# A change to a kernel

A Trainium2 kernel in Tile for eight cores. Each change is traced through the code before it is run; then its result is given, and at the end why.

## The inputs

From the reference program:

~~~python
D_MODEL = 1024
BATCH = 1
SEQ = 512
DEPTH = 1
HEAD_DIM = 64
RWKV_HEADS = 8
RWKV_WIDTH = RWKV_HEADS * HEAD_DIM
ATT_Q_HEADS = 8
ATT_KV_HEADS = 2
ATT_GROUP = ATT_Q_HEADS // ATT_KV_HEADS
ATT_WIDTH = ATT_Q_HEADS * HEAD_DIM
KV_WIDTH = ATT_KV_HEADS * HEAD_DIM
WINDOW = 128
BLOCK = 128
DECAY_LORA = 32
ICLR_LORA = 32
GATE_LORA = 96
D_FF = 2816
N_BRANCH = 2
RMS_EPS = 1e-6
GN_EPS = 64e-5
RWKV_COLS = 3 * RWKV_WIDTH + DECAY_LORA + ICLR_LORA + GATE_LORA
ATT_COLS = ATT_WIDTH + 2 * KV_WIDTH
GATE_COLS = N_BRANCH * D_MODEL
IN_COLS = RWKV_COLS + ATT_COLS + GATE_COLS
kernel_name = "rwkv7_swa_sink_macaron_hybrid"
_first_inputs = setup_float32
_narrow_inputs = setup_float32
~~~

The reference program's inputs, by name, type and shape, before any split over the cores:

~~~text
x: bfloat16 [1, 512, 1024]
ffn1_norm: bfloat16 [1, 1024]
ffn1_w_gate: bfloat16 [1, 1024, 2816]
ffn1_w_up: bfloat16 [1, 1024, 2816]
ffn1_w_down: bfloat16 [1, 2816, 1024]
mix_norm: bfloat16 [1, 1024]
w_in: bfloat16 [1, 1024, 4512]
rwkv_mu: bfloat16 [1, 1696]
rwkv_w0: bfloat16 [1, 512]
rwkv_w_lora_up: bfloat16 [1, 32, 512]
rwkv_a0: bfloat16 [1, 512]
rwkv_a_lora_up: bfloat16 [1, 32, 512]
rwkv_g_lora_up: bfloat16 [1, 96, 512]
rwkv_k_k: bfloat16 [1, 512]
rwkv_k_a: bfloat16 [1, 512]
rwkv_r_k: bfloat16 [1, 8, 64]
rwkv_ln_w: bfloat16 [1, 512]
rwkv_ln_b: bfloat16 [1, 512]
attn_q_norm: bfloat16 [1, 64]
attn_k_norm: bfloat16 [1, 64]
attn_sinks: bfloat16 [1, 8]
w_branch_rwkv: bfloat16 [1, 512, 1024]
w_branch_attn: bfloat16 [1, 512, 1024]
w_out: bfloat16 [1, 1024, 1024]
ffn2_norm: bfloat16 [1, 1024]
ffn2_w_gate: bfloat16 [1, 1024, 2816]
ffn2_w_up: bfloat16 [1, 1024, 2816]
ffn2_w_down: bfloat16 [1, 2816, 1024]
final_norm: bfloat16 [1, 1024]
~~~

## The kernel

This version passes the check below. Parts that the changes do not touch are left out, as marked.

~~~python
import contextlib
from concourse import mybir, bass
RG = [list(range(8))]
BF = mybir.dt.bfloat16
F32 = mybir.dt.float32
U16 = mybir.dt.uint16
ACT = mybir.ActivationFunctionType
OP = mybir.AluOpType
AX = mybir.AxisListType
EXP_SET = "exp_and_others"
D, T, FF, NW = 1024, 512, 352, 800
MT = [(0, 128), (128, 128), (256, 96)]
def input_shard_spec():
    s = ("core_a", "core_b", "hbm")
    spec = {}
    for f in ("ffn1", "ffn2"):
        spec[f + "_w_gate"] = (None, None, s)
        spec[f + "_w_up"] = (None, None, s)
        spec[f + "_w_down"] = (None, s, None)
    for n in ("rwkv_w0", "rwkv_a0", "rwkv_k_k", "rwkv_k_a", "rwkv_ln_w", "rwkv_ln_b", "attn_sinks"):
        spec[n] = (None, s)
    spec["rwkv_r_k"] = (None, s, None)
    for n in ("rwkv_w_lora_up", "rwkv_a_lora_up", "rwkv_g_lora_up"):
        spec[n] = (None, None, s)
    return spec
def kernel(tc, ins, outs):
    nc = tc.nc
    mm = nc.tensor.matmul
    act = nc.scalar.activation
    V, G = nc.vector, nc.gpsimd
    with tc.sbuf_pool(name="sb", bufs=1) as sb, tc.sbuf_pool(name="tmp", bufs=2) as tp, tc.psum_pool(
        name="psb", bufs=6
    ) as ppb, tc.psum_pool(name="psa", bufs=2) as ppa:
        def bank(name, dt=F32, tag="b"):
            pool = ppb if tag == "b" else ppa
            return pool.tile([128, 512] if dt == F32 else [128, 1024], dt, name=name, tag=tag)
        def late(inst, after):
            tc.add_manual_dep(
                inst.ins, after.ins.name,
                mybir.DependencyInfo(mybir.DependencyClass.Sync, mybir.DependencyReason.DATA), reason="late",
            )
        def const_mask(name, shape, dt, steps):
            t = sb.tile(shape, dt, name=name)
            G.memset(t[:], 1.0)
            for pat, cop, base, cm in steps:
                G.affine_select(
                    out=t[:], in_=t[:], pattern=pat, compare_op=cop, fill=0.0, base=base, channel_multiplier=cm
                )
            return t
        ident = const_mask("ident", [128, 128], BF, [([[-1, 128]], OP.is_equal, 0, 1)])
        ones = sb.tile([128, 128], BF, name="ones")
        V.memset(ones[:], 1.0)
        onew = sb.tile([128, 512], BF, name="onew", tag="f2a")
        V.memset(onew[:], 1.0)
        onef = sb.tile([128, 128], F32, name="onef")
        V.memset(onef[:], 1.0)
        dcol = sb.tile([128, 1], BF, name="dcol")
        V.memset(dcol[:], 1.0 / D)
        avg = sb.tile([128, 1], F32, name="avg")
        V.memset(avg[:], 1.0 / 128)
        mhalf = sb.tile([128, 8], F32, name="mhalf")
        V.memset(mhalf[:], -0.5)
        identf = sb.tile([128, 128], F32, name="identf")
        V.tensor_copy(identf[:], ident[:])
        pid = nc.sync.partition_id()
        gpar = nc.gpsimd.snap(nc.gpsimd.partition_id() % 2)
        xt = [sb.tile([128, D], BF, name=f"x{i}", tag=f"x{i}") for i in range(4)]
        for i in range(4):
            nc.sync.dma_start(xt[i][:], ins["x"][0, i * 128 : (i + 1) * 128, :])
        w = {}
        def load_ffn(f, after=None):
            ds = []
            for nm in ("gate", "up"):
                t = sb.tile([128, 8, FF], BF, name=f"{f}{nm}", tag=f"w{nm}")
                src = ins[f"{f}_w_{nm}"][0].rearrange("(k p) f -> p k f", p=128)
                ds.append(nc.sync.dma_start(t[:, 0:4, :], src[:, 0:4, :]))
                ds.append(nc.sync.dma_start(t[:, 4:8, :], src[:, 4:8, :]))
                w[f + nm] = t
            t = sb.tile([128, 3, D], BF, name=f"{f}down", tag="wdown")
            ds.append(nc.sync.dma_start(t[:, 0:2, :], ins[f"{f}_w_down"][0, 0:256, :].rearrange("(k p) d -> p k d", p=128)))
            ds.append(nc.sync.dma_start(t[0:96, 2, :], ins[f"{f}_w_down"][0, 256:352, :]))
            w[f + "down"] = t
            if after is not None:
                for d in ds:
                    late(d, after)
        rows = sb.tile([32, 128], BF, name="rows")
        V.memset(rows[:], 0.0)
        nc.scalar.dma_start(rows[0:8, :], ins["ffn1_norm"][0].rearrange("(k p) -> k p", p=128))
        load_ffn("ffn1")
        for j, n in ((1, "mix_norm"), (2, "ffn2_norm")):
            nc.sync.dma_start(rows[j * 8 : j * 8 + 8, :], ins[n][0].rearrange("(k p) -> k p", p=128))
        nc.sync.dma_start(rows[24:25, 0:64], ins["rwkv_mu"][0:1, 1536:1600])
        nc.sync.dma_start(rows[25:26, 0:96], ins["rwkv_mu"][0:1, 1600:1696])
        nc.sync.dma_start(rows[26:27, 0:64], ins["attn_q_norm"][0:1, :])
        nc.sync.dma_start(rows[27:28, 0:64], ins["attn_k_norm"][0:1, :])
        xo = sb.tile([64, D], BF, name="xo")
        nc.sync.dma_start(xo[:], ins["x"][0, bass.ds(pid * 64, 64), :])
        win = sb.tile([128, 8, NW], BF, name="win")
        wsrc = ins["w_in"][0].rearrange("(k p) c -> p k c", p=128)
        nc.sync.dma_start(win[:, :, 192:352], wsrc[:, :, 1536:1696])
        for j in range(3):
            nc.sync.dma_start(win[:, :, j * 64 : j * 64 + 64], wsrc[:, :, bass.ds(pid * 64 + j * 512, 64)])
        brow = sb.tile([1, 768], BF, name="brow")
        for j in range(3):
            nc.sync.dma_start(brow[:, j * 64 : j * 64 + 64], ins["rwkv_mu"][0:1, bass.ds(pid * 64 + j * 512, 64)])
        for j, n in enumerate(("rwkv_k_k", "rwkv_k_a")):
            nc.sync.dma_start(brow[:, 192 + j * 64 : 256 + j * 64], ins[n][0:1, :])
        nc.sync.dma_start(brow[:, 320:384], ins["rwkv_r_k"][0])
        nc.sync.dma_start(brow[:, 384:448], ins["attn_q_norm"][0:1, :])
        nc.sync.dma_start(brow[:, 448:512], ins["attn_k_norm"][0:1, :])
        nc.sync.dma_start(brow[:, 512:576], ins["rwkv_ln_w"][0:1, :])
        nc.sync.dma_start(brow[:, 576:640], ins["rwkv_ln_b"][0:1, :])
        nc.sync.dma_start(brow[:, 640:641], ins["attn_sinks"][0:1, :])
        wza = sb.tile([65, 128], BF, name="wza")
        V.memset(wza[:], 0.0)
        nc.sync.dma_start(wza[0:32, 0:64], ins["rwkv_w_lora_up"][0])
        nc.sync.dma_start(wza[32:64, 64:128], ins["rwkv_a_lora_up"][0])
        nc.sync.dma_start(wza[64:65, 0:64], ins["rwkv_w0"][0:1, :])
        nc.sync.dma_start(wza[64:65, 64:128], ins["rwkv_a0"][0:1, :])
        wgl = sb.tile([96, 64], BF, name="wgl")
        nc.sync.dma_start(wgl[:], ins["rwkv_g_lora_up"][0])
        nc.sync.dma_start(win[:, :, 352:416], wsrc[:, :, bass.ds(pid * 64 + 1696, 64)])
        kvh = nc.sync.snap(pid // 4)
        nc.sync.dma_start(win[:, :, 416:480], wsrc[:, :, bass.ds(kvh * 64 + 2208, 64)])
        nc.sync.dma_start(win[:, :, 480:544], wsrc[:, :, bass.ds(kvh * 64 + 2336, 64)])
        for j in range(2):
            nc.sync.dma_start(
                win[:, :, 544 + j * 128 : 672 + j * 128], wsrc[:, :, bass.ds(pid * 128 + 2464 + j * 1024, 128)]
            )
        frow = sb.tile([1, D], BF, name="frow")
        nc.sync.dma_start(frow[:], ins["final_norm"][0:1, :])
        up_i = const_mask("up_i", [128, 128], BF, [([[1, 128]], OP.is_ge, 0, -1)])
        up_s = const_mask("up_s", [128, 128], BF, [([[1, 128]], OP.is_gt, 0, -1)])
        lo_s = const_mask("lo_s", [128, 128], BF, [([[-1, 128]], OP.is_gt, 0, 1)])
        esh = const_mask("esh", [128, 128], BF, [([[0, 128]], OP.is_ge, -127, 1), ([[-1, 128]], OP.is_ge, 0, 0)])
        dsh = const_mask("dsh", [128, 128], BF, [([[-1, 128]], OP.is_equal, 1, 1)])
        G.tensor_tensor(dsh[:], dsh[:], ident[:], OP.subtract)
        amask = sb.tile([128, 2, 256], BF, name="amask")
        G.memset(amask[:], 0.0)
        G.memset(amask[:, 1, 0:128], -1e30)
        for j in range(2):
            G.affine_select(out=amask[:, j, :], in_=amask[:, j, :], pattern=[[1, 256]], compare_op=OP.is_gt, fill=-1e30, base=0, channel_multiplier=-1)
            G.affine_select(out=amask[:, j, :], in_=amask[:, j, :], pattern=[[-1, 256]], compare_op=OP.is_ge, fill=-1e30, base=128, channel_multiplier=1)
        sel = sb.tile([128, 4, 64], BF, name="sel")
        G.memset(sel[:], 0.0)
        vb, qvb = (sb.tile([128, 4, 128], BF, name=n) for n in ("vb", "qvb"))
        gl = sb.tile([128, 4, 128], F32, name="gl")
        yg = sb.tile([128, 4, 128], BF, name="yg")
        for t in (vb, qvb, gl):
            G.memset(t[:], 0.0)
        pw_out = {}
        for n in ("LakT", "AT0", "A0", "MrbT", "MrkT"):
            pw_out[n] = sb.tile([128, 4, 128], BF, name=n)
            G.memset(pw_out[n][:], 0.0)
        def bc(ap, n=4):
            return ap.unsqueeze(1).to_broadcast([ap.shape[0], n, ap.shape[1]])
        E_ = mybir.EngineType
        order = tc.manual_schedule(engines={E_.PE, E_.Activation, E_.DVE, E_.Pool})
        order.__enter__()
        selb = sb.tile([128, 16], F32, name="selb")
        V.tensor_reduce(selb[:], ident[:].rearrange("p (r q) -> p q r", r=8), AX.X, OP.add)
        for i in range(4):
            V.tensor_copy(sel[:, i, i * 16 : i * 16 + 16], selb[:])
        pairm = sb.tile([128, 2, 64], F32, name="pairm")
        for h in range(2):
            V.tensor_tensor(pairm[:, h, :], identf[:, 0:64], identf[:, 64:128], OP.add)
        def warm(src, n):
            wu = bank("wu", tag="a")
            for _ in range(n):
                n_ = src.shape[-1]
                mm(wu[:, 0:n_], lhsT=ident[:], rhs=src, start=True, stop=True, skip_group_check=True)
        wu0 = bank("wu0", tag="a")
        for _ in range(8):
            mm(wu0[:], lhsT=ones[:], rhs=onew[:], start=True, stop=True, skip_group_check=True)
        cols = sb.tile([128, 32], F32, name="cols")
        rt_ps = bank("rt_ps", BF, "a")
        nc.tensor.transpose(rt_ps[:, 0:8], rows[0:8, :], ident[0:8, 0:8])
        V.tensor_copy(cols[:, 0:8], rt_ps[:, 0:8])
        nc.scalar.preload_act_table_set("silu_and_others")
        ss1 = sb.tile([128, 4], F32, name="ss1")
        xps = [bank(f"xps{k}", BF) for k in range(4)]
        for i in range(4):
            junk = tp.tile([128, D], BF, name="junk", tag="j2")
            act(junk[:], xt[i][:], ACT.Square, accum_out=ss1[:, i : i + 1])
            for k in range(8):
                nc.tensor.transpose(
                    xps[k // 2][:, (k % 2) * 512 + i * 128 : (k % 2) * 512 + i * 128 + 128],
                    xt[i][:, k * 128 : k * 128 + 128],
                    ident[:],
                )
        rs1 = sb.tile([128, 4], F32, name="rs1")
        V.tensor_scalar(ss1[:], ss1[:], 1.0 / D, 1e-6, OP.mult, OP.add)
        G.tensor_tensor(rs1[:], ss1[:], mhalf[:, 0:4], OP.pow)
        xn = [sb.tile([128, 4, T], BF, name=f"xn{h}", tag=f"xe{h}") for h in range(2)]
        for k in range(8):
            src = xps[k // 2][:, (k % 2) * 512 : (k % 2) * 512 + 512]
            if k % 2 == 1:
                act(xn[k // 4][:, k % 4, :], src, ACT.Copy, scale=cols[:, k : k + 1])
            else:
                V.tensor_scalar(xn[k // 4][:, k % 4, :], src, cols[:, k : k + 1], None, OP.mult)
        rb1 = sb.tile([128, T], F32, name="rb1")
        def make_rb1():
            dg1 = sb.tile([128, 4, 128], F32, name="dg1", tag="f2a")
            prb = bank("prb", tag="a")
            for i in range(4):
                V.tensor_scalar(dg1[:, i, :], identf[:], rs1[:, i : i + 1], None, OP.mult)
                mm(prb[:, i * 128 : i * 128 + 128], lhsT=onef[:], rhs=dg1[:, i, :], start=(i == 0), stop=(i == 3))
            act(rb1[:], prb[:], ACT.Copy)
        hs_last = [None]
        def ffn(f, rhs, rb, recv, cc, first=None, khalf=False, after_silu=None):
            ps_, hs, sgs = {}, [], []
            for mi in range(3):
                ps_["gate", mi] = bank(f"pgate{mi}")
            for ks in (range(4), range(4, 8)) if khalf else ():
                for mi, (m0, mn) in enumerate(MT):
                    for k in ks:
# ... lines 217 to 220 left out
            for nm in ("gate", "up"):
                for mi, (m0, mn) in enumerate(MT):
# ... lines 223 to 231 left out
                    if nm == "gate":
                        tg = sb.tile([128, T], F32, name="tg", tag=f"ft{mi}")
# ... lines 234 to 239 left out
                    else:
                        h = sb.tile([128, T], BF, name=f"ffh{mi}")
# ... lines 242 to 248 left out
            for q in range(4):
                part = sb.tile([128, 4, 256], BF, name=f"part{q}")
                pds_ = [bank("pd") for a in range(2)]
                def down(a, mis):
                    for ii in range(2):
                        i = 2 * a + ii
                        for mi in mis:
                            m0, mn = MT[mi]
                            mm(
                                pds_[a][:, ii * 256 : ii * 256 + 256], lhsT=hs[mi][0:mn, i * 128 : i * 128 + 128],
                                rhs=w[f + "down"][0:mn, mi, q * 256 : q * 256 + 256],
                                start=(mi == 0 and ii == 0), stop=True, skip_group_check=True,
                            )
                def evac(a):
                    dst = part[:, 2 * a : 2 * a + 2, :].rearrange("p i d -> p (i d)")
                    if a == 0:
                        V.tensor_copy(dst, pds_[a][:])
                    else:
                        act(dst, pds_[a][:], ACT.Copy)
                if q == 0:
# ... lines 269 to 272 left out
                    evac(1)
                else:
                    for a in range(2):
                        down(a, range(3))
                        evac(a)
                inc = cc.remote_dma_broadcast_einops(
                    recv[q][:].rearrange("p i d -> p (i d)"), part[:].rearrange("p i d -> p (i d)"),
                    remote_sem=cc.sems[q], rearrange="R (S q) F -> S (R q) F",
                )
                cc.wait_inc(cc.sems[q], inc, acquire=[recv[q][:]])
        def new_recv(n):
            return [sb.tile([128, 4, 256], BF, name=f"recv{n}{q}", tag=f"recv{q}") for q in range(4)]
        def new_every(n):
            return (
                [sb.tile([128, T, 4], BF, name=f"ev{n}{h}", tag=f"ev{h}" if n == 1 else f"xe{h}") for h in range(2)],
                sb.tile([128, 8, 64], F32, name=f"rbn{n}"),
            )
# ... lines 290 to 292 left out
        c1 = c1s.enter_context(
            tc.collective(replica_groups=RG, shared_outs=[t[:] for t in (*recv, *ev1, rbm)], sems=7)
        )
        ffn("ffn1", lambda k: xn[k // 4][:, k % 4, :], rb1, recv, c1, make_rb1, after_silu=lambda: nc.scalar.preload_act_table_set(EXP_SET))
# ... lines 297 to 299 left out
        icol = sb.tile([128, 2], F32, name="icol")
# ... lines 301 to 308 left out
        def send_half(cc, s0, ps, half, gcol, ev, sq):
            pv = ps[half][:, 0:256].rearrange("p (k t) -> p k t", k=4)
            hb = sb.tile([128, 64, 4], BF, name=f"hb{half}")
# ... lines 312 to 314 left out
            )
            inc = cc.remote_dma_broadcast_einops(
                ev[half][:].rearrange("p (r t) k -> p r (t k)", r=8), hb[:].rearrange("p t k -> p (t k)"),
                remote_sem=cc.sems[s0 + half], repeat="R p f -> S p R f",
            )
            cc.wait_inc(cc.sems[s0 + half], inc, acquire=[ev[half][:]])
            hb_last[0] = hb
            act(sq[:, half * 4 : half * 4 + 4, :], pv, ACT.Square)
        def send_rstd(cc, s0, sq, rb, mid, pre=None):
# ... lines 324 to 328 left out
            rs = sb.tile([64, 1], F32, name="rs")
            V.tensor_scalar(rs[:], pm[0:64, 0:1], 1e-6, None, OP.add)
            G.tensor_tensor(rs[:], rs[:], mhalf[0:64, 0:1], OP.pow)
            dg = sb.tile([64, 64], F32, name="dg")
            V.tensor_scalar(dg[:], identf[0:64, 0:64], rs[:], None, OP.mult)
            pr_ = bank("prb2", tag="a" if cc is c1 else "b")
            mm(pr_[:, 0:64], lhsT=onef[0:64, :], rhs=dg[:], start=True, stop=True)
            mid()
            rl = sb.tile([128, 64], F32, name="rl")
            V.tensor_copy(rl[:], pr_[:, 0:64])
            inc = cc.remote_dma_broadcast_einops(
                rb[:], rl[:], remote_sem=cc.sems[s0 + 2], repeat="R p f -> S p R f"
            )
            cc.wait_inc(cc.sems[s0 + 2], inc, acquire=[rb[:]])
        pb1 = bank("pb1", tag="b")
        mm(pb1[:], lhsT=ones[0:1, :], rhs=brow[:, 0:512], start=True, stop=True)
        bcv = sb.tile([128, 512], BF, name="bcv")
# ... lines 346 to 348 left out
        bcl = sb.tile([128, 129], F32, name="bcl")
        act(bcl[:], pb2[:, 0:129], ACT.Copy)
        MU, KK, KA, RK, QN, KN = (bcv[:, a:b] for a, b in ((0, 192), (192, 256), (256, 320), (320, 384), (384, 448), (448, 512)))
        fnb = sb.tile([128, 512], BF, name="fnb")
# ... lines 353 to 359 left out
        x1f = sb.tile([128, 512], F32, name="x1f")
        sq1 = sb.tile([128, 8, 64], BF, name="sq", tag="sq")
        def sum_shard(q):
            for e in range(2):
                o = ps1[q // 2][:, (2 * q + e) % 4 * 64 : (2 * q + e) % 4 * 64 + 64]
                for i in range(4):
                    mm(o, lhsT=recv[q][:, i, e * 128 : e * 128 + 128], rhs=sel[:, i, :], start=False, stop=True, skip_group_check=True)
        def htok(k, i):
            return ev1[k // 4][:, i * 128 : i * 128 + 128, k % 4]
        def hall(k):
            return ev1[k // 4][:, :, k % 4]
        def t4(name, dt=BF):
            return sb.tile([128, 4, 64], dt, name=name)
        def b4(ap):
            return ap.unsqueeze(2).to_broadcast([128, 4, 64])
        def flat(t):
            return t[:].rearrange("p a b -> p (a b)")
        def gate_mm(p, j, ks):
            for k in ks:
                mm(p[:], lhsT=win[:, k, 544 + j * 128 : 672 + j * 128], rhs=hall(k), start=(k == 0), stop=(k == 7))
        def pl1_mm(ks):
            for k in ks:
                mm(pl1[0:64, :], lhsT=win[:, k, 192:256], rhs=hall(k), start=(k == 0), stop=(k == 7))
        def prk_mm(j, ks, iis=(0, 1)):
            for ii in iis:
                for k in ks:
                    mm(
                        prk[j][:, ii * 192 : ii * 192 + 192], lhsT=htok(k, 2 * j + ii), rhs=win[:, k, 0:192],
                        start=(k == 0 and ii == 0), stop=True, skip_group_check=True,
                    )
        shp1 = sb.tile([64, T + 1], F32, name="shp1")
        lt = sb.tile([65, T], BF, name="lt")
# ... lines 392 to 402 left out
        def first_half():
            pl1_mm(range(2, 4))
        def before():
            warm(win[:, 0, 0:512], 3)
            pl1_mm(range(2))
        send_rstd(c1, 4, sq1, rbm, first_half, before)
        c1s.close()
        snk8 = sb.tile([128, 1], F32, name="snk8")
        V.tensor_scalar(snk8[:], bcl[:, 128:129], 8.0, None, OP.mult)
        qkn = sb.tile([64, 1], F32, name="qkn")
# ... lines 413 to 415 left out
        gsrc = sb.tile([128, 2, 8, 64], BF, name="gsrc", tag="frow")
        gall = [sb.tile([128, 8, 64], BF, name=f"gall{j}") for j in range(2)]
        yAll = sb.tile([128, 8, 64], BF, name="yAll")
        yRll = sb.tile([128, 8, 64], BF, name="yRll")
        ev2, rb2 = new_every(2)
        ycc = contextlib.ExitStack()
        cy = ycc.enter_context(
            tc.collective(
                replica_groups=RG, shared_outs=[gall[0][:], gall[1][:], yAll[:], yRll[:], ev2[0][:], ev2[1][:], rb2[:]], sems=7
            )
        )
        def a2a(n, dst, src):
            inc = cy.remote_dma_broadcast_einops(dst, src, remote_sem=cy.sems[n], rearrange="R P S F -> S P R F")
            cy.wait_inc(cy.sems[n], inc, acquire=[dst])
        rbf = rbm[:].rearrange("p r t -> p (r t)")
        rt = sb.tile([128, 4], F32, name="rt")
        sho1 = sb.tile([64, T], F32, name="sho1", tag="x0")
        pm_ = sb.tile([128, 4, 192], BF, name="pmu", tag="brow")
        rkv = sb.tile([128, 4, 192], F32, name="rkv")
        def prk_src(i):
            return prk[i // 2][:, (i % 2) * 192 : (i % 2) * 192 + 192]
# ... lines 437 to 448 left out
        rtq = sb.tile([128, 4], F32, name="rtq")
        pqk = [None, None]
        def qk_mm(j, iis=(0, 1)):
            if 0 in iis:
                pqk[j] = bank(f"pqk{j}", tag="a")
            for ii in iis:
                for k in range(8):
                    mm(
                        pqk[j][:, ii * 192 : ii * 192 + 192], lhsT=htok(k, 2 * j + ii), rhs=win[:, k, 352:544],
                        start=(k == 0), stop=(k == 7),
                    )
        shp2 = sb.tile([96, T + 1], F32, name="shp2")
        sho2 = sb.tile([96, T], F32, name="sho2", tag="x2")
# ... lines 462 to 469 left out
        for j in range(2):
# ... lines 471 to 473 left out
            if j == 0:
                mm(pd_[:, 192:384], lhsT=esh[:], rhs=pm_[:, 0, :], start=False, stop=True)
            else:
                mm(pd_[:, 0:384], lhsT=esh[:], rhs=pm_[:, 1:3, :].rearrange("p a b -> p (a b)"), start=False, stop=True)
        th = sb.tile([128, 4, 128], F32, name="th", tag="f2a")
# ... lines 479 to 482 left out
        CW = -0.5 * 0.6065306597126334
# ... lines 484 to 504 left out
        E2 = sb.tile([128, 2, 4, 64], BF, name="E2")
# ... lines 506 to 512 left out
        kss = sb.tile([128, 4], F32, name="kss")
# ... lines 514 to 518 left out
        kin = sb.tile([128, 4], F32, name="kin")
        TR1 = sb.tile([128, 4, 128], BF, name="TR1")
        TR2 = sb.tile([128, 4, 192], BF, name="TR2")
# ... lines 522 to 524 left out
        qkv = sb.tile([128, 4, 192], F32, name="qkv")
        qsq = sb.tile([128, 4, 128], F32, name="qsq", tag="part2")
        qf = sb.tile([128, 4, 2], F32, name="qf")
        def qk_raw(j):
            act(qsq[:, 2 * j : 2 * j + 2, :], pqk[j][:, 0:384].rearrange("p (a b) -> p a b", a=2)[:, :, 0:128], ACT.Square)
            act(qkv[:, 2 * j : 2 * j + 2, :].rearrange("p a b -> p (a b)"), pqk[j][:, 0:384], ACT.Copy)
        Er = t4("Er")
        act(flat(Er), pc2[:, 0:256], ACT.Exp)
        Pc = sb.tile([64, 2, 64], F32, name="Pc")
# ... lines 534 to 548 left out
        dP = sb.tile([64, 2, 64], F32, name="dP")
# ... lines 550 to 557 left out
        vm = sb.tile([128, 4], F32, name="vm")
# ... lines 559 to 563 left out
        Ts = [
            sb.tile([128, 4, 128], BF, name=f"T{j}", **({"tag": "x1"} if j == 0 else {})) for j in range(3)
# ... lines 566 to 577 left out
        bon = sb.tile([128, 4], F32, name="bon")
# ... lines 579 to 581 left out
        def pair_mm(lhs, rhs, sl):
            p = bank("pw")
            for i in range(4):
                mm(p[:, i * 128 : i * 128 + 128], lhsT=lhs[sl, i, :], rhs=rhs[sl, i, :], start=True, stop=True)
            return p
        def pair_mask(p, mask, name):
            o = pw_out[name]
            V.copy_predicated(o[:], bc(mask[:].bitcast(U16)), p[:].rearrange("p (a b) -> p a b", a=4))
            return o
# ... lines 591 to 594 left out
        AT = pair_mask(pAT, up_s, "AT0")
        A = pair_mask(pA0, lo_s, "A0")
# ... lines 597 to 601 left out
        gths = [sb.tile([128, T], F32, name=f"gth{j}", tag=f"ft{j}") for j in range(2)]
        X = sb.tile([128, 4, 128], BF, name="X")
# ... lines 604 to 609 left out
        def cp(eng, o, i):
            if eng == "a":
                act(o, i, ACT.Copy)
            else:
                V.tensor_copy(o, i)
        qkT = sb.tile([64, 2, T], BF, name="qkT", tag="x3")
        pqt = [None, None]
        def qk_transpose(c, src):
            pqt[c] = bank("pqt", BF, "a")
            for i in range(4):
                nc.tensor.transpose(pqt[c][0:64, i * 128 : i * 128 + 128], src[:, i, :], ident[:])
        def qk_evac(c):
            if c == 0:
                act(qkT[:, 0, :], pqt[0][0:64, 0:512], ACT.Copy, scale=qkn[:])
            else:
                act(qkT[:, 1, :], pqt[1][0:64, 0:512], ACT.Copy)
        pscs = [None, None]
        def scores(j, iis=(0, 1)):
            if 0 in iis:
                pscs[j] = bank("psc", tag="a")
            psc = pscs[j]
            for ii in iis:
                i = 2 * j + ii
                mm(psc[:, ii * 256 : ii * 256 + 256], lhsT=ident[:], rhs=amask[:, int(i == 0), :], start=(ii == 0), stop=True, skip_group_check=True)
                c0 = 128 if i == 0 else 0
                mm(
                    psc[:, ii * 256 + c0 : ii * 256 + 256], lhsT=qkT[:, 0, i * 128 : i * 128 + 128],
                    rhs=qkT[:, 1, i * 128 - 128 + c0 : i * 128 + 128], start=False, stop=True, skip_group_check=True,
                )
        mx = sb.tile([128, 4], F32, name="mx")
        nmx = sb.tile([128, 4], F32, name="nmx")
        pr = sb.tile([128, 4, 256], BF, name="pr", tag="xo")
        den = sb.tile([128, 4], F32, name="den")
        esk = sb.tile([128, 4], F32, name="esk")
        def row_max(j, iis=(0, 1)):
            for ii in iis:
                i = 2 * j + ii
                V.tensor_reduce(mx[:, i : i + 1], pscs[j][:, ii * 256 : ii * 256 + 256], AX.X, OP.max)
            if 1 in iis:
                js = slice(2 * j, 2 * j + 2)
                V.tensor_scalar(nmx[:, js], mx[:, js], snk8[:], -0.125, OP.max, OP.mult)
        def exps(j, iis=(0, 1)):
            for i in (2 * j + ii for ii in iis):
                act(pr[:, i, :], pscs[j][:, i % 2 * 256 : i % 2 * 256 + 256], ACT.Exp, bias=nmx[:, i : i + 1], scale=0.125, accum_out=den[:, i : i + 1])
        def probs():
            act(esk[:], nmx[:], ACT.Exp, bias=bcl[:, 128:129])
            V.tensor_tensor(den[:], den[:], esk[:], OP.add)
            V.reciprocal(den[:], den[:])
        prT = sb.tile([128, 4, 2, 128], BF, name="prT", tag="recv1")
        yA = sb.tile([128, 8, 64], BF, name="yA")
# ... lines 660 to 685 left out
        def qk_norm():
            rt2 = rt[:].unsqueeze(2).to_broadcast([128, 4, 2])
            V.tensor_reduce(qf[:], qsq[:].rearrange("p a (c b) -> p a c b", c=2), AX.X, OP.add)
            V.tensor_tensor(qf[:], qf[:], rtq[:].unsqueeze(2).to_broadcast([128, 4, 2]), OP.mult)
            V.tensor_scalar(qf[:], qf[:], 1e-6, None, OP.add)
            qff = qf[:].rearrange("p a c -> p (a c)")
            G.tensor_tensor(qff, qff, mhalf[:, 0:8], OP.pow)
        def qk_scale():
            rt2 = rt[:].unsqueeze(2).to_broadcast([128, 4, 2])
            V.tensor_tensor(qf[:], qf[:], rt2, OP.mult)
            G.tensor_tensor(kb[:], qkv[:, :, 64:128], qf[:, :, 1:2].to_broadcast([128, 4, 64]), OP.mult)
            G.tensor_tensor(qraw[:], qkv[:, :, 0:64], qf[:, :, 0:1].to_broadcast([128, 4, 64]), OP.mult)
            G.tensor_tensor(vb[:, :, bass.ds(gpar * 64, 64)], qkv[:, :, 128:192], b4(rt[:]), OP.mult)
        yR = sb.tile([128, 8, 64], BF, name="yR")
        sgb = sb.tile([96, T], BF, name="sgb")
        gt, qv = t4("gt", F32), t4("qv", F32)
        for lev in range(7):
# ... lines 703 to 719 left out
            for s in range(2):
                xb = tp.tile([128, 2, 128], BF, name="xb", tag=f"xb{s}")
                xbs.append(xb)
                if lev < 6:
                    nxt = tp.tile([128, 4, 128], BF, name="nxt", tag=f"nxt{s}")
                    st[s][2], st[s][3] = nxt[:, 0:2, :], nxt[:, 2:4, :]
                    w_ = 512 if lev < 5 else 256
                    if s == 0:
                        cp("a", flat(nxt)[:, 0:w_], nx[s][:, 0:w_])
                cp("va"[s] if lev in (1, 2, 3) else "av"[s] if lev == 6 else "v", flat(xb), st[s][0][:, 0:256])
                if lev < 6 and s == 1:
                    cp("a", flat(nxt)[:, 0:w_], nx[s][:, 0:w_])
# ... lines 732 to 773 left out
                G.tensor_tensor(gths[0][:], gths[0][:], rbf, OP.mult)
            elif lev == 6:
                scores(1)
                pgt[1] = bank("pgt1")
                act(flat(gt), pg_[:, 0:256], ACT.Copy)
                G.tensor_tensor(gl[:, :, bass.ds(gpar * 64, 64)], gt[:], bc(bcl[:, 0:64]), OP.mult)
                G.tensor_tensor(qvb[:, :, bass.ds(gpar * 64, 64)], qv[:], gt[:], OP.mult)
        cp("a", X[:, 0:2, :].rearrange("p a b -> p (a b)"), st[0][0][:, 0:256])
        cp("v", X[:, 2:4, :].rearrange("p a b -> p (a b)"), st[1][0][:, 0:256])
        W = lambda i: X[:, i, 0:64]
        Z = lambda i: X[:, i, 64:128]
        pG = bank("pG")
        GT = sb.tile([64, 2, 64], F32, name="GT")
        for c in (0, 1):
            mm(pH[0:64, c * 64 : c * 64 + 64], lhsT=Bh[:, c, :], rhs=Z(c), start=False, stop=True, skip_group_check=True)
        mm(pG[0:64, 64:128], lhsT=W(1), rhs=Bh[:, 1, :], start=True, stop=True)
        mm(pG[0:64, 128:192], lhsT=W(2), rhs=Bh[:, 2, :], start=True, stop=True)
        mm(pH[0:64, 128:192], lhsT=Bh[:, 2, :], rhs=Z(2), start=False, stop=True, skip_group_check=True)
        S = sb.tile([64, 3, 64], F32, name="S")
        Sb = sb.tile([64, 3, 64], BF, name="Sb")
        def state(c):
            o = pH[0:64, c * 64 : c * 64 + 64]
            mm(o, lhsT=GT[:, c - 1, :], rhs=S[:, c - 1, :], start=False, stop=True, skip_group_check=True)
            if c < 2:
                V.tensor_copy(S[:, c, :], o)
                V.tensor_copy(Sb[:, c, :], S[:, c, :])
            else:
                V.tensor_copy(Sb[:, c, :], o)
        V.tensor_copy(S[:, 0, :], pH[0:64, 0:64])
        V.tensor_tensor(GT[:], pG[0:64, 64:192].rearrange("p (a b) -> p a b", a=2), dP[:], OP.add)
        V.tensor_copy(Sb[:, 0, :], S[:, 0, :])
        row_max(0, (1,))
        pYs, yrs = [], sb.tile([128, 4], F32, name="yrs")
        ysq, yss = t4("ysq", F32), sb.tile([128, 4], F32, name="yss")
        def y_bank(i):
            return pYs[max(i - 1, 0)][:, (i == 1) * 64 : (i == 1) * 64 + 64]
        def y_start(i):
            if i != 1:
                pYs.append(bank("pY"))
            y = y_bank(i)
            mm(y, lhsT=MrkT[:, i, :], rhs=vc[:, i, :], start=(i != 1), stop=True, skip_group_check=True)
            mm(y, lhsT=MrbT[:, i, :], rhs=Z(i), start=False, stop=True, skip_group_check=True)
        def y_state(i):
            mm(y_bank(i), lhsT=QT[:, i, :], rhs=Sb[:, i - 1, :], start=False, stop=True, skip_group_check=True)
        def y_sq(i):
            act(ysq[:, i, :], y_bank(i), ACT.Square, accum_out=yss[:, i : i + 1])
        def y_pow(a, b):
            V.tensor_scalar(yss[:, a:b], yss[:, a:b], 1.0 / 64, 64e-5, OP.mult, OP.add)
            G.tensor_tensor(yrs[:, a:b], yss[:, a:b], mhalf[:, a:b], OP.pow)
        def y_gain(i):
            o = yg[:, i, :].rearrange("p (e c) -> p e c", e=2)
            V.tensor_tensor(o, bc(y_bank(i), 2), gl[:, i, :].rearrange("p (e c) -> p e c", e=2), OP.mult)
        def send_gate(j):
            act(gsrc[:, j], gths[j][:].rearrange("p (s t) -> p s t", s=8), ACT.Tanh, scale=0.5)
            a2a(j and 3, gall[j][:], gsrc[:, j])
        QT = sb.tile([64, 4, 128], BF, name="QT")
        for i in range(4):
            mm(pQ[0:64, i * 128 : i * 128 + 128], lhsT=W(i), rhs=MrbT[:, i, :], start=False, stop=True, skip_group_check=True)
        act(flat(QT), pQ[0:64, :], ACT.Copy)
        send_gate(0)
        y_start(0)
        y_start(1)
        gate_mm(pgt[1], 1, [0])
        state(1)
        row_max(1, (0,))
        y_state(1)
        y_start(2)
        state(2)
        row_max(1, (1,))
        y_sq(0)
        y_sq(1)
        y_state(2)
        y_start(3)
        y_state(3)
        y_sq(2)
        y_sq(3)
        exps(0, (0,))
        y_pow(0, 3)
        y_pow(3, 4)
        exps(0, (1,))
        gate_mm(pgt[1], 1, range(1, 4))
        exps(1)
        for i in range(4):
            y_gain(i)
        pyt = [bank(f"pyt{h}") for h in range(2)]
        dgy = sb.tile([128, 4, 128], BF, name="dgy")
        for i in range(4):
            V.tensor_scalar(dgy[:, i, :], ident[:], yrs[:, i : i + 1], None, OP.mult)
            o = pyt[i // 2][:, i % 2 * 128 : i % 2 * 128 + 128]
            mm(o, lhsT=qvb[:, i, :], rhs=ident[:], start=(i % 2 == 0), stop=True, skip_group_check=True)
        for i in range(4):
            o = pyt[i // 2][:, i % 2 * 128 : i % 2 * 128 + 128]
            mm(o, lhsT=yg[:, i, :], rhs=dgy[:, i, :], start=False, stop=True, skip_group_check=True)
        probs()
        yRf = yR[:].rearrange("p a b -> p (a b)")
        act(yRf[:, 0:256], pyt[0][:, 0:256], ACT.Copy, scale=0.5)
        act(yRf[:, 256:512], pyt[1][:, 0:256], ACT.Copy, scale=0.5)
        for i in range(4):
            V.tensor_scalar(pr[:, i, :], pr[:, i, :], den[:, i : i + 1], None, OP.mult)
        a2a(2, yRll[:], yR[:])
        gate_mm(pgt[1], 1, range(4, 8))
        V.tensor_tensor(gths[1][:], pgt[1][:], rbf, OP.mult)
        attend()
        a2a(1, yAll[:], yA[:])
        wb = [sb.tile([128, 4, D], BF, name=f"wb{j}") for j in range(2)]
        for j, n in enumerate(("w_branch_rwkv", "w_branch_attn")):
            late(nc.sync.dma_start(wb[j][:], ins[n][0].rearrange("(j p) d -> p j d", p=128)), gate_inst)
        wo = sb.tile([128, 8, D], BF, name="wo")
        late(nc.sync.dma_start(wo[:], ins["w_out"][0].rearrange("(k p) d -> p k d", p=128)), gate_inst)
        load_ffn("ffn2", gate_inst)
        pA = [bank(f"pA{h}", tag="a") for h in range(2)]
        pR = bank("pR")
        yps = [sb.tile([128, 4, 64], BF, name=f"yp{j}") for j in range(2)]
        def pair_sum(j, y):
            v = y[:].rearrange("p (j e) t -> p j e t", e=2)
            V.tensor_tensor(yps[j][:], v[:, :, 0, :], v[:, :, 1, :], OP.add)
        def branch(p, j, dts, d0=0):
            for dt in dts:
                for r in range(4):
                    mm(
                        p[:, (dt - d0) * 64 : (dt - d0) * 64 + 64], lhsT=wb[j][:, r, dt * 128 : dt * 128 + 128], rhs=yps[j][:, r, :],
                        start=(dt == d0 and r == 0), stop=True, skip_group_check=True,
                    )
        def gated(p, j, half, name, c0=None):
            c0 = half * 256 if c0 is None else c0
            m = sb.tile([128, 4, 64], BF, name=f"{name}{half}")
            V.scalar_tensor_tensor(
                m[:], gall[j][:, half * 4 : half * 4 + 4, :], 1.0,
                p[:, c0 : c0 + 256].rearrange("p (k t) -> p k t", k=4), OP.add, OP.mult,
            )
            return m
        def proj_out(ms, ks, dts):
            for k in ks:
                for dt in dts:
                    mm(
                        ps2[dt // 4][:, dt % 4 * 64 : dt % 4 * 64 + 64], lhsT=wo[:, k, dt * 128 : dt * 128 + 128], rhs=ms[k // 4][:, k % 4, :],
                        start=False, stop=True, skip_group_check=True,
                    )
        pair_sum(0, yRll)
        branch(pR, 0, range(8))
        ps2 = [bank(f"ps2{h}") for h in range(2)]
        for h in range(2):
            mm(ps2[h][:, 0:256], lhsT=identf[:], rhs=x1f[:, h * 256 : h * 256 + 256], start=True, stop=True, skip_group_check=True)
        mR = [gated(pR, 0, h, "mR") for h in range(2)]
        pair_sum(1, yAll)
        mA = []
        for h in range(2):
            branch(pA[h], 1, range(4 * h, 4 * h + 4), 4 * h)
            m = gated(pA[h], 1, h, "mA", 0)
            V.tensor_tensor(m[:], m[:], mR[h][:], OP.add)
            mA.append(m)
        proj_out(mA, range(4), range(8))
        x2f = sb.tile([128, 512], F32, name="x2f", tag="x1f")
        sq2 = sb.tile([128, 8, 64], BF, name="sq2", tag="sq")
        for half in range(2):
            proj_out(mA, range(4, 8), range(4 * half, 4 * half + 4))
            send_half(cy, 4, ps2, half, 16, ev2, sq2)
        for h in range(2):
            act(x2f[:, h * 256 : h * 256 + 256], ps2[h][:, 0:256], ACT.Copy)
        x3 = []
        def residual():
            x3.extend(bank(f"x3{c}", tag="a") for c in range(2))
            for c in range(2):
                for h in range(2):
                    for j in range(2):
                        dt = 4 * h + 2 * c + j
                        mm(
                            x3[c][h * 64 : h * 64 + 64, j * 128 : j * 128 + 128], lhsT=x2f[:, dt * 64 : dt * 64 + 64], rhs=identf[:],
                            start=(j == 0), stop=True, skip_group_check=True,
                        )
        warm(win[:, 0, 0:512], 4)
        send_rstd(cy, 4, sq2, rb2, lambda: None, residual)
        ycc.close()
        recv2 = new_recv(2)
        oall = [sb.tile([128, 8, 256], BF, name=f"oall{h}", tag=f"ev{h}") for h in range(2)]
        c2s = contextlib.ExitStack()
        c2 = c2s.enter_context(tc.collective(replica_groups=RG, shared_outs=[t[:] for t in (*recv2, *oall)], sems=6))
        ffn("ffn2", lambda k: ev2[k // 4][:, :, k % 4], rb2[:].rearrange("p r t -> p (r t)"), recv2, c2, khalf=True)
        fss = sb.tile([128, 2], F32, name="fss")
        for q in (0, 1, 2, 3):
            hp = q // 2 * 64
            for i in range(4):
                mm(
                    x3[q % 2][hp : hp + 64, 0:256], lhsT=sel[:, i, :], rhs=recv2[q][:, i, :],
                    start=False, stop=True, skip_group_check=True,
                )
            if q >= 2:
                fj = tp.tile([128, 256], F32, name="fj", tag="j2")
                act(fj[:], x3[q % 2][:, 0:256], ACT.Square, accum_out=fss[:, q - 2 : q - 1])
        pf = bank("pf")
        for c in range(2):
            mm(pf[:, 0:1], lhsT=pairm[:].rearrange("p a b -> p (a b)"), rhs=fss[:, c : c + 1], start=(c == 0), stop=(c == 1))
        fr = sb.tile([128, 1], F32, name="fr")
        V.tensor_scalar(fr[:], pf[:, 0:1], 1.0 / D, 1e-6, OP.mult, OP.add)
        G.tensor_tensor(fr[:], fr[:], mhalf[:, 0:1], OP.pow)
        ob = sb.tile([128, 512], BF, name="ob")
        odst = outs[0][0].rearrange("(r p) (h c x) -> h c p r x", p=64, h=2, c=2)
        for c in range(2):
            cs = slice(c * 256, c * 256 + 256)
            V.scalar_tensor_tensor(ob[:, cs], x3[c][:, 0:256], fr[:], fnb[:, cs], OP.mult, OP.mult)
            inc = c2.remote_dma_broadcast_einops(oall[c][:], ob[:, cs], remote_sem=c2.sems[4 + c], repeat="R p f -> S p R f")
            c2.wait_inc(c2.sems[4 + c], inc, acquire=[oall[c][:]])
        c2s.close()
        for c in range(2):
            for h in range(2):
                (nc.sync if h else nc.scalar).dma_start(odst[h, c], oall[c][h * 64 : h * 64 + 64])
        order.__exit__(None, None, None)
~~~

## The check

Each version is built for the chip and then run in the instruction-level simulator with its race detector on. The run must end, and the outputs must be finite and agree with the reference within bounds. A version can fail by a data race, a semaphore race, a deadlock, NaN or inf, wrong values, a read of memory that it has not written, or a refusal by the build. The simulator fills memory that was never written with NaN and refuses most reads of bytes that still belong to an earlier tile. Tile gives a tile its slot at its first write; tiles of one tag take their slots in the order in which the code first writes them, while other ready work may be reordered; a deadlock over slots is found when the kernel is built.

## Change 1, to the kernel above

~~~diff
--- before.py
+++ after.py
@@ -1,5 +1,6 @@
 import contextlib
 from concourse import mybir, bass
+from concourse.replica_groups import PhysicalAddress, get_dma_mask_from_physical, logical_to_physical_core_id
 RG = [list(range(8))]
 BF = mybir.dt.bfloat16
 F32 = mybir.dt.float32
@@ -971,10 +972,22 @@
         for c in range(2):
             cs = slice(c * 256, c * 256 + 256)
             V.scalar_tensor_tensor(ob[:, cs], x3[c][:, 0:256], fr[:], fnb[:, cs], OP.mult, OP.mult)
-            inc = c2.remote_dma_broadcast_einops(oall[c][:], ob[:, cs], remote_sem=c2.sems[4 + c], repeat="R p f -> S p R f")
-            c2.wait_inc(c2.sems[4 + c], inc, acquire=[oall[c][:]])
+        for arm in tc.SwitchCoreId([E_.Pool, E_.SP], n=128):
+            rank = arm.logical % 8
+            node = arm.logical - rank
+            root = logical_to_physical_core_id(node)
+            pa = PhysicalAddress.from_phys(root)
+            masks = [get_dma_mask_from_physical(logical_to_physical_core_id(node + r), root) for r in range(8)]
+            for c in range(2):
+                c2.remote_dma(
+                    oall[c][:, rank, :], ob[:, c * 256 : c * 256 + 256], remote_sem=c2.sems[4 + c],
+                    pid=pa.pnc, routing_id=pa.rid, dma_engine_mask=masks[rank],
+                )
+            if rank == 0:
+                for c in range(2):
+                    c2.wait_inc(c2.sems[4 + c], sum(m.bit_count() for m in masks), acquire=[oall[c][:]])
+                for c in range(2):
+                    for h in range(2):
+                        nc.sync.dma_start(odst[h, c], oall[c][h * 64 : h * 64 + 64])
         c2s.close()
-        for c in range(2):
-            for h in range(2):
-                (nc.sync if h else nc.scalar).dma_start(odst[h, c], oall[c][h * 64 : h * 64 + 64])
         order.__exit__(None, None, None)
~~~

### Trace

1. The hunks, in the diff's order.
 - The import line adds `PhysicalAddress`, `get_dma_mask_from_physical` and `logical_to_physical_core_id`.
 - In the final `for c in range(2)` loop, the broadcast of `ob[:, cs]` into `oall[c][:]` and its `wait_inc` on `c2.sems[4 + c]` are removed. The `scalar_tensor_tensor` that writes `ob` stays.
 - A `tc.SwitchCoreId([E_.Pool, E_.SP], n=128)` block is added, with two `c2.remote_dma` calls in each arm. They write `oall[c][:, rank, :]` and use `c2.sems[4 + c]`.
 - In arms with `rank == 0` there are two waits and four output DMAs on `nc.sync`.
 - After `c2s.close()`, the four output DMAs that every core ran, split over sync and scalar, are removed.

2. Names. `E_` is bound to `mybir.EngineType` before `order`, and `E_.Pool` is already used there; `E_.SP` is a new member name. `PhysicalAddress` has its `pnc` and `rid` read. `masks` is a list of eight integers, summed by `m.bit_count()`. The definitions of the three imported names and of `SwitchCoreId` are not printed, so their legality stays open and is not guessed at.

3. Arms by hand.
 - Logical 0: `rank = 0`, `node = 0`, root is physical(0), and the source mask is `masks[0]`, core 0 to itself.
 - Logical 3: `rank = 3`, `node = 0`, same root, mask `masks[3]`.
 - Logical 7: `rank = 7`, mask `masks[7]`.
 - Logical 127: `rank = 7`, `node = 120`, root is physical(120).
 With `RG = [list(range(8))]`, only arms 0 to 7 are taken. Every taken arm targets the same core, logical 0.

4. Shapes. `oall[h]` is `[128, 8, 256]` BF, so `oall[c][:, rank, :]` is `[128, 256]`. `ob[:, c * 256 : c * 256 + 256]` is also `[128, 256]` BF. Rank 0 fills `[:, 0, :]` and rank 7 fills `[:, 7, :]`, so the eight writes are disjoint and cover all 8 x 256 columns. Sizes and dtypes agree; no index leaves the tile.

5. Does the gathered data have the layout the output expects? The removed broadcast `R p f -> S p R f` put sender R's block at index R of the middle dimension on each receiver. The new writes put sender `rank` at the same index. `odst[h, c]` is then written from `oall[c][h * 64 : h * 64 + 64]`, shape `[64, 8, 256]`, matching `p r x` with r = 8 and x = 256. Row `r * 64 + p` is still filled from core r, so the values on core 0 are unaffected.

6. Is `ob` complete before the sends? The two `scalar_tensor_tensor` instructions on VectorE write `ob[:, 0:256]` and `ob[:, 256:512]`. The sends read those same slices of one tile. The access is written on a tracked tile, so the dependency is visible to the framework. A stale read is not shown by these lines.

7. Semaphore totals. Each of eight senders makes one transfer per c on `c2.sems[4 + c]`, with engine mask `masks[rank]`. Core 0 waits for `sum(m.bit_count() for m in masks)`. If each mask were 16 bits, the total would be 8 x 16 = 128; with 4 bits it would be 32. The Trainium skill's page on DMA bandwidth and descriptors says each participating engine posts its own +1 after its data and that only the full count means the data landed. A sum of engine counts fits that scheme, provided `remote_dma` posts one per mask bit, which is not printed. Could c = 0 increments satisfy the c = 1 wait? No: the indices are 4 and 5, separate semaphores within `sems=6`, while `ffn` uses `cc.sems[q]` for q = 0 to 3.

8. Do cores 1 to 7 hang for a missing increment? They have no `wait_inc` on semaphores 4 and 5 after the change, and no sender targets them. The removed `wait_inc` goes together with the removed local arrival. Core 0 keeps its wait and receives from all eight ranks. No circular wait appears in the printed lines.

9. Is the destination on core 0 ready? `oall` carries the tags `ev0` and `ev1`, sized for the earlier `ev1` tiles and reused here. It is listed in `shared_outs` when `c2` is opened, before `ffn("ffn2", ...)`, just as it was for the removed broadcast. How `remote_dma` itself consults readiness is not printed; no line shows a premature write.

10. Does core 0 read `oall` too early? Both waits name `acquire=[oall[c][:]]` and precede the four `nc.sync.dma_start(odst[h, c], ...)` lines in the arm. The block therefore states arrival before the read. The four output DMAs cover (h, c) = (0,0), (1,0), (0,1), (1,1), so core 0's output is complete.

11. What do the other cores write to `outs[0]`? Before, the loop `for c ... for h ... dma_start(odst[h, c], ...)` had no condition: each of eight cores wrote all 512 rows. The view `outs[0][0].rearrange("(r p) (h c x) -> h c p r x", p=64, h=2, c=2)` is local to each core, with no destination core in it.
 After the change the only writes to `odst` stand under `if rank == 0:`.
 - Core 0: 4 writes, whole output.
 - Core 3: the two `remote_dma` calls, then the arm ends; 0 writes.
 - Core 7: likewise 0 writes.

12. Could one write serve all cores because `outs[0]` is one buffer? Then the earlier version would have had eight cores writing the same DRAM bytes, with no printed order between their final DMAs, under a race detector that it passed. That reading fits badly; separate, replicated outputs fit the unconditional loop and the broadcast to all eight. The Trainium skill's overview places HBM at the core-pair level, but does not say how output tensors are bound. `remote_dma` here fills SBUF `oall` on core 0 only, so nothing else carries the result into cores 1 to 7.

13. What would be in those outputs? The check's simulator fills memory never written with NaN. If the comparison covers each core's output, cores 1 to 7 present NaN in all 512 x 1024 elements. If it takes only core 0, the result is finite and step 5 keeps it right. The printed code has no output spec that names a single core.

14. Remaining places. The Trainium skill's PSUM rules are not engaged: `x3` and `fnb` are read as before. The second queue for output goes away, which costs only time. The 128-way switch inside `manual_schedule` is an unseen builder path and stays a residual build risk.

15. Weighing. The data path to core 0 closes at steps 4, 5, 7 and 10. The strongest fault shown is that seven cores no longer write their output, which meets the finite test as NaN if all cores are compared. The remaining doubt is whether the comparison reads only core 0, plus the unseen builder behaviour of the switch. The forecast is failure through NaN in outputs of the cores other than rank 0, with a substantial chance that core 0 alone decides and the version passes.

Verdict before the run: it produces NaN or inf (chance of passing: 40 in 100).

### Result

The version passed the check.

## Why change 1 passed

A near version read memory that it had not written, or went out of bounds:

~~~text
concourse.bass_interp.WorkerFailure: Worker process crashed during simulation: 2 (exit code 1), 3 (exit code 1), 4 (exit code 1), 6 (exit code 1), 7 (exit code 1), 8 (exit code 1)
Worker 2 raised RuntimeError: Attempt to read data for sbuf tensor oall0_1434 (id: 209) accessed memory that's potentially conflicting with
- ev10_326 (line 288, id: 60)
(The other workers' errors are in this exception's `raised`, and on stderr.)
~~~

From that version to this one:

~~~diff
--- before.py
+++ after.py
@@ -973,5 +973,5 @@
             cs = slice(c * 256, c * 256 + 256)
             V.scalar_tensor_tensor(ob[:, cs], x3[c][:, 0:256], fr[:], fnb[:, cs], OP.mult, OP.mult)
-        for arm in tc.SwitchCoreId([mybir.EngineType.Pool], n=128):
+        for arm in tc.SwitchCoreId([E_.Pool, E_.SP], n=128):
             rank = arm.logical % 8
             node = arm.logical - rank
@@ -987,7 +987,7 @@
                 for c in range(2):
                     c2.wait_inc(c2.sems[4 + c], sum(m.bit_count() for m in masks), acquire=[oall[c][:]])
+                for c in range(2):
+                    for h in range(2):
+                        nc.sync.dma_start(odst[h, c], oall[c][h * 64 : h * 64 + 64])
         c2s.close()
-        for c in range(2):
-            for h in range(2):
-                (nc.sync if h else nc.scalar).dma_start(odst[h, c], oall[c][h * 64 : h * 64 + 64])
         order.__exit__(None, None, None)
~~~

The easiest place to break is a core that reads `oall` without having received it. The two `remote_dma` calls address only the group's root (`pid=pa.pnc, routing_id=pa.rid`), so on the other seven cores nothing fills `oall`. Its tag, `ev0` or `ev1`, leaves the bytes with an earlier tile.

The near version kept the four output reads after `c2s.close()`, on every core. Here a `wait_inc` executes nothing itself: it announces a count, and this core's later accesses to the acquired buffer wait for it. A read after the join waits for the largest count over the arms, and the join pads the arms that announced less up to that count. Such a read is therefore not held for ever on a core without arrivals. It goes ahead and meets old bytes. The message names this: worker 2 read `oall0_1434` where `ev10_326` still lay. Six workers crashed; that the others failed alike is likely, since only worker 2's text is printed.

Here those reads stand under `if rank == 0:`, after `wait_inc` with `acquire=[oall[c][:]]`. The only core that reads is the one that receives eight slices, `oall[c][:, rank, :]`, for rank 0 to 7. `E_.SP` in the switch list goes with the `nc.sync` DMAs now inside an arm.

The other seven cores no longer write `odst`. The pass shows that the check accepts this. The printed lines do not show why: the likely reason is that it does not compare those outputs. Nothing was run on a chip.

The trace in hindsight. Step 15 went wrong. Step 11 rightly found that only `if rank == 0:` writes `odst`, and step 13 gave both branches fairly. Step 15 then let the branch "If the comparison covers each core's output" carry the forecast over the other, core 0 only, although step 5 had shown that core's values right. No printed line says that all eight outputs are compared; the check says only "the outputs". In the passing version seven cores write no output, and the check finds no fault in that.

Step 12 inferred separate outputs from the unconditional loop, which shows only that every core wrote, not what is compared; the run does not settle whether the outputs are separate.

Steps 7, 8 and 10 treat `wait_inc` as a wait that core 0 performs. It only announces a count, and the later read of `oall` is what is held. The conclusions of these steps stand.

Step 9 saw the tags `ev0` and `ev1` but not their point: any core outside rank 0 that read `oall` would meet the earlier tile. The printed reads all lie in the rank 0 arm.

To carry over. When a broadcast becomes a gather to one core, check that every read of the destination moves under that core's arm, since the other cores receive nothing there: unless they wrote the tile themselves, it holds an earlier tile's bytes, as here, or bytes never written. Do not forecast NaN from outputs left unwritten on the other cores unless something shows that they are compared.
